# A change to a kernel

A Trainium2 kernel in raw Bass. Each change is traced through the code before it is run; then its result is given, and at the end why.

## The inputs

From the reference program:

~~~python
D_MODEL = 1024
BATCH = 1
SEQ = 256
DEPTH = 1
DEC_BATCH = 8
DEC_SEQ = 8
PAST_LEN = 1024
PAGE_SIZE = 128
N_META = 16
RMS_EPS = 1e-6
D_INNER = 2 * D_MODEL
SSD_HEADDIM = 64
SSD_HEADS = D_INNER // SSD_HEADDIM
SSD_GROUPS = 8
D_STATE = 128
CONV_W = 4
CONV_DIM = D_INNER + 2 * SSD_GROUPS * D_STATE
SSD_CHUNK = 128
ATTN_HEADS = 16
ATTN_KV_HEADS = 4
HEAD_DIM = 64
ATTN_REP = ATTN_HEADS // ATTN_KV_HEADS
ATTN_DIM = ATTN_HEADS * HEAD_DIM
KV_DIM = ATTN_KV_HEADS * HEAD_DIM
ATTN_SCALE = HEAD_DIM ** -0.5
Q_BLOCK = 128
FORGET_BIAS = 8.0
IN_DIM = D_INNER + CONV_DIM + SSD_HEADS + ATTN_DIM + 2 * KV_DIM + ATTN_HEADS + 2 * D_MODEL
N_EXPERT_GROUPS = 4
EXPERTS_PER_GROUP = 8
N_EXPERTS = N_EXPERT_GROUPS * EXPERTS_PER_GROUP
TOP_K = 2
D_EXPERT = 512
MOE_BLOCK = 128
kernel_name = 'hybrid_ssd_fox_hmoe_decoder_step'
~~~

The reference program's inputs, by name, type and shape:

~~~text
x_prompt: float32 [1, 256, 1024]
x_sample: float32 [8, 8, 1024]
cache_k: float32 [1, 80, 128, 4, 64]
cache_v: float32 [1, 80, 128, 4, 64]
cache_logf: float32 [1, 80, 128, 16]
state_ssm: float32 [1, 8, 32, 64, 128]
state_conv: float32 [1, 8, 3, 4096]
page_table: int32 [8, 8]
meta_tokens: float32 [16, 1024]
norm1_g: float32 [1, 1024]
w_in: float32 [1, 1024, 9776]
conv_w: float32 [1, 4, 4096]
conv_b: float32 [1, 4096]
dt_bias: float32 [1, 32]
a_log: float32 [1, 32]
d_skip: float32 [1, 32]
ssd_norm_g: float32 [1, 2048]
b_forget: float32 [1, 16]
w_ssd_br: float32 [1, 2048, 1024]
w_attn_br: float32 [1, 1024, 1024]
w_out: float32 [1, 1024, 1024]
norm2_g: float32 [1, 1024]
w_router_group: float32 [1, 1024, 4]
b_router_group: float32 [1, 4]
w_router_expert: float32 [1, 1024, 32]
b_router_expert: float32 [1, 32]
w_exp_gate: float32 [1, 32, 1024, 512]
w_exp_up: float32 [1, 32, 1024, 512]
w_exp_down: float32 [1, 32, 512, 1024]
final_norm_g: float32 [1024]
~~~

## The kernel

This version passes the check below. Parts that the changes do not touch are left out, as marked.

~~~python
import concourse.bass as bass
from concourse import mybir
from contextlib import ExitStack
F32 = mybir.dt.float32
I32 = mybir.dt.int32
U32 = mybir.dt.uint32
ALU = mybir.AluOpType
ACT = mybir.ActivationFunctionType
AX = mybir.AxisListType
P = 128
D = 1024
KT = D // P
# ... lines 13 to 24 left out
HP = 64
NH = 32
G = 8
N = 128
CONV_DIM = 4096
AH = 16
KVH = 4
HD = 64
PAST = 1024
PAGE = 128
NPG = PAST // PAGE
POOL = 80
C_Z, C_X, C_DT, C_Q, C_K, C_F, C_GS = 0, 2048, 6144, 6176, 7200, 7712, 7728
C_B = C_X + D_INNER
C_C = C_B + G * N
EPS = 1e-6
NEG = -1e30
NE = 32
DE = 512
BLK = 32
# ... lines 45 to 50 stand in the diff
    return ap.to_broadcast(list(shape))
def setup_phase(nc, A, S, sem):
    with ExitStack() as ctx:
        def tsb(name, shape, dt=F32):
            return ctx.enter_context(nc.sbuf_tensor(name, shape, dt))
        rows64 = tsb("param_rows", [64, P])
        convw_rows = tsb("convw_rows", [P, P])
        sc_rows = tsb("sc_rows", [P, 6, P])
        brow = tsb("brow", [P, 112])
        w_dt = tsb("w_dt", [P, KT, 32])
        w_kvf = tsb("w_kvf", [P, KT, 528])
        xsq = tsb("xsq", [P, D])
        xn = tsb("xn", [P, 3, D])
        ss = tsb("ss", [P, 4])
        small = tsb("small", [P, 3, 48])
        sp_e = tsb("sp_e", [P, 3, 48])
        sp_w = tsb("sp_w", [P, 3, 48])
        sp_l = tsb("sp_l", [P, 3, 48])
        sp_d = tsb("sp_d", [P, 3, 48])
        sp_z = tsb("sp_z", [P, 3, 48])
        dta_rep = tsb("dta_rep", [NS, NH, HP])
        a_neg = tsb("a_neg", [P, 32])
        ps = [ctx.enter_context(nc.psum_tensor(f"ps{i}", [P, 512], F32)) for i in range(8)]
# ... lines 74 to 109 left out
        def _(pool):
# ... lines 111 to 122 left out
            def keep(t, pattern, base, cm, fill=0.0, op=ALU.is_ge):
# ... lines 124 to 188 left out
        def _(v):
# ... lines 190 to 204 left out
            for t, r in enumerate(ROWS):
                for h in range(2):
                    v.wait_ge(tr_ps, 2 * t + h + 1)
                    v.tensor_tensor(S["xnT"][:, 4 * h:4 * h + 4, COL[t]:COL[t] + r],
                                    ps[2 * (t % 2) + h][:, :].rearrange("p (k c) -> p k c", c=P)[:, :, 0:r],
                                    bc(S["gcol"][:, 16 + 4 * h:20 + 4 * h].unsqueeze(2), [P, 4, r]),
# ... lines 211 to 228 left out
            v.tensor_scalar(sp_d[:, :, :], sp_w[:, :, :], 1.0, 1e-30, ALU.subtract, ALU.max)
            v.drain()
            v.reciprocal(sp_d[:, :, :], sp_d[:, :, :])
            v.tensor_scalar(sp_z[:, :, :], sp_w[:, :, :], 1.0, None, ALU.is_equal)
# ... lines 233 to 247 left out
            v.scalar_tensor_tensor(S["dta"][:, :, :], small[:, :, 0:32], -1.0,
                                   bc(a_neg[:, :].unsqueeze(1), [P, 3, 32]), ALU.mult, ALU.mult)
            v.drain()
            v.tensor_copy(dta_rep[:, :, :], bc(S["dta"][0:NS, 2, :].unsqueeze(2), [NS, NH, HP])).then_inc(dt_ok, 1)
# ... lines 252 to 255 left out
            v.tensor_copy(S["lf_rep"][:, :, :], bc(S["lf"][0:64, 2, :].unsqueeze(2), [64, 16, 8]))
# ... lines 257 to 331 left out
def ssd_phase(nc, A, S, sem):
    with ExitStack() as ctx:
        def tsb(name, shape, dt=F32):
            return ctx.enter_context(nc.sbuf_tensor(name, shape, dt))
# ... lines 336 to 356 left out
        ps = [ctx.enter_context(nc.psum_tensor(f"psg{i}", [P, 512], F32)) for i in range(8)]
# ... lines 358 to 364 left out
        ht_ps, ht_ev, st_ps, hp_ok, y_ps, y_raw, y_sqd, y_rs, y_n, yt_ps, yt_ev = (
            sem(n) for n in ("ht_ps", "ht_ev", "st_ps", "hp_ok", "y_ps", "y_raw", "y_sqd", "y_rs", "y_n", "yt_ps",
# ... lines 367 to 416 left out
        def _(pool):
# ... lines 418 to 422 left out
            with pool.Fori(0, G) as g:
                for t, r in enumerate(ROWS):
                    pool.tensor_tensor(r4[0:r, t, :].rearrange("k (h i) -> k h i", h=4)[:, :, 0:r],
                                       bc(le[t][0:r, 0:r].unsqueeze(1), [r, 4, r]),
                                       bc(S["dta"][0:r, t, bass.ds(4 * g, 4)].unsqueeze(2), [r, 4, r]),
# ... lines 428 to 447 left out
                for t, r in enumerate(ROWS):
                    pool.wait_ge(tok_ev, 3 * g + t + 1)
                    x4 = tok[0:r, t, 0:256].rearrange("k (h p) -> k h p", h=4)
                    for dst, by in ((xdt, S["dt"][0:r, t, bass.ds(4 * g, 4)]),
                                    (xw, S["w_end"][0:r, t, bass.ds(4 * g, 4)]),
                                    (dx, S["dskip"][0:r, bass.ds(4 * g, 4)])):
                        i = pool.tensor_tensor(dst[0:r, t, :].rearrange("k (h p) -> k h p", h=4), x4,
                                               bc(by.unsqueeze(2), [r, 4, HP]), ALU.mult)
                    i.then_inc(x_ok, 1)
                pool.tensor_tensor(bm[:, :, :], bc(tok[0:64, 2, 256:384].unsqueeze(1), [NS, NSEQ, N]),
                                   bc(S["seg8"][:, :].unsqueeze(2), [NS, NSEQ, N]), ALU.mult).then_inc(b_ok, 1)
# ... lines 459 to 466 left out
        def _(act):
# ... lines 468 to 504 left out
            def y_out(g):
                for h in range(2):
                    act.wait_ge(yt_ps, 2 * g + h + 1)
                    act.activation(S["yT"][:, bass.ds(2 * g + h, 1), :], ps[6 + h][:, 0:T].unsqueeze(1), ACT.Identity,
# ... lines 509 to 517 left out
        def _(v):
            v.sem_inc(hs_ev, 2)
            v.wait_ge(zero_ok, 1)
            with v.Fori(0, G) as g:
# ... lines 522 to 542 left out
                for t, r in enumerate(ROWS):
                    v.wait_ge(e4_ok, 3 * g + t + 1)
                    e = e4[0:r, t, :].rearrange("k (h i) -> k h i", h=4)[:, :, 0:r]
                    v.tensor_tensor(e, e, bc(cbm[0:r, t, 0:r].unsqueeze(1), [r, 4, r]), ALU.mult).then_inc(m_ok, 1)
                for t in range(3):
# ... lines 548 to 552 left out
                    else:
                        v.tensor_tensor(hp[:, t, :].rearrange("n (h p) -> n h p", h=4),
                                        hp[:, t - 1, :].rearrange("n (h p) -> n h p", h=4),
                                        bc(S["dec"][:, t, bass.ds(4 * g, 4)].unsqueeze(2), [P, 4, HP]), ALU.mult)
# ... lines 557 to 559 left out
                for t, r in enumerate(ROWS):
                    v.wait_ge(y_ps, 3 * g + t + 1)
                    if t == 0:
                        v.tensor_tensor(y[0:r, t, :], ps[4 + t][0:r, 0:256], dx[0:r, t, :], ALU.add)
                    else:
                        v.tensor_tensor(yo[0:r, t, :].rearrange("k (h p) -> k h p", h=4),
                                        ps[4 + t][0:r, 256:512].rearrange("k (h p) -> k h p", h=4),
                                        bc(S["eac"][0:r, t, bass.ds(4 * g, 4)].unsqueeze(2), [r, 4, HP]), ALU.mult)
# ... lines 568 to 578 left out
                for a in range(2):
                    v.tensor_tensor(hso[:, a, :, :], h0[:, a, :, :],
                                    bc(S["dec_s"][:, bass.ds(2 * g + a, 1), :].rearrange("p o s -> p (o s)")
                                       .unsqueeze(2), [P, NSEQ, N]), ALU.mult)
# ... lines 583 to 596 left out
        def _(pe):
# ... lines 598 to 607 left out
            def chunks(g):
# ... lines 609 to 650 left out
                for t, r in enumerate(ROWS):
# ... lines 652 to 667 left out
                    mm.then_inc(y_ps, 1)
# ... lines 669 to 711 left out
def attention_phase(nc, A, S, sem):
    with ExitStack() as ctx:
        def tsb(name, shape, dt=F32):
            return ctx.enter_context(nc.sbuf_tensor(name, shape, dt))
# ... lines 716 to 722 left out
        ptab = tsb("page_table", [1, NSEQ * NPG], I32)
# ... lines 724 to 735 left out
        ps = [ctx.enter_context(nc.psum_tensor(f"psa{i}", [P, 512], F32)) for i in range(4)]
# ... lines 737 to 769 left out
        def _(sp):
            sp.dma_start(ptab[:, :], A["page_table"].rearrange("(a s) b -> a (s b)", a=1)).then_inc(tab_in, 16)
            sp.wait_ge(tab_in, 16)
            def load_kv(s, half, wait):
                pages = [sp.value_load(ptab[0:1, bass.ds(s * NPG + b, 1)], min_val=0, max_val=POOL - 1)
# ... lines 775 to 777 left out
                for b, pg in enumerate(pages):
                    sp.dma_start(kpg[:, half, b, :].unsqueeze(1), ck[:, bass.ds(pg, 1), :]).then_inc(kv_half[half], 16)
                if wait:
                    sp.wait_ge(so_ps, s - 1)
                for b, pg in enumerate(pages):
                    sp.dma_start(vpg[:, half, b, :].unsqueeze(1), cv[:, bass.ds(pg, 1), :]).then_inc(kv_half[half], 16)
            with sp.Fori(0, NSEQ) as s:
                for b in range(NPG):
                    pg = sp.value_load(ptab[0:1, bass.ds(s * NPG + b, 1)], min_val=0, max_val=POOL - 1)
# ... lines 787 to 793 left out
        def _(pool):
# ... lines 795 to 803 left out
            pool.tensor_scalar(selfneg[:, :, :], S["self01"][:, :, :], 1.0, -NEG, ALU.subtract, ALU.mult)
            pool.drain()
            pool.wait_ge(q_blk, 16)
            with pool.Fori(0, NSEQ) as s:
# ... lines 808 to 811 left out
                pool.tensor_copy(scur[:, :].rearrange("k (h q) -> k h q", q=8),
                                 bc(idn[:, bass.ds(16 * s, 16)].unsqueeze(2), [P, 16, 8]))
# ... lines 814 to 817 left out
        def _(act):
# ... lines 819 to 837 left out
            def o_out(t):
                act.wait_ge(o_ps, t + 1)
                act.activation(S["oT"][:, bass.ds(t, 1), 0:256], ps[6][:, 0:256].unsqueeze(1), ACT.Copy)
                act.activation(S["oT"][:, bass.ds(t, 1), 320:336], ps[6][:, 256:272].unsqueeze(1),
# ... lines 842 to 870 left out
        def _(v):
# ... lines 872 to 881 left out
            with v.Fori(0, 8) as t:
                for g2 in range(2):
                    o = 64 - 64 * g2
                    h = head(t, g2)
                    v.tensor_scalar(qpad[o:o + 16, g2, :], bc(S["ones"][o:o + 16, 0:1], [16, T]),
# ... lines 887 to 893 left out
                for g2 in range(2):
# ... lines 895 to 902 left out
                    for c in range(3):
                        r, n = qrows[c], keys[c]
                        v.tensor_reduce(nm[0:r, 3 * g2 + c:3 * g2 + c + 1], sc[0:r, g2, c, 0:n], AX.X, ALU.max,
# ... lines 906 to 931 left out
            def seq(s, last, next_):
                v.wait_ge(ss_ps, s + 1)
                v.tensor_reduce(mx[:, 0:1], psc[:, :, :].rearrange("p a c -> p (a c)"), AX.X,
                                ALU.max).then_inc(cur_free, 1)
                v.tensor_reduce(mx[:, 1:2], ps[6][:, 0:NS], AX.X, ALU.max)
# ... lines 937 to 940 left out
                v.tensor_tensor(mx[:, 4:5], mx[:, 2:3], mx[:, 3:4], ALU.subtract).then_inc(m_ok2, 1)
# ... lines 942 to 1079 left out
def merge_phase(nc, A, S, sem):
    with ExitStack() as ctx:
        def tsb(name, shape, dt=F32):
            return ctx.enter_context(nc.sbuf_tensor(name, shape, dt))
# ... lines 1084 to 1093 left out
        ps = [ctx.enter_context(nc.psum_tensor(f"psm{i}", [P, 512], F32)) for i in range(8)]
# ... lines 1095 to 1106 left out
        def _(sp):
            def load(m, h):
                sp.dma_start(wm[h][:, 0:8, :], win[:, :, bass.ds(m * P + C_GS, P)]).then_inc(wg_half[h], 16)
                sp.dma_start(wm[h][:, 8:16, :], win[:, :, bass.ds(m * P + C_GS + D, P)]).then_inc(wg_half[h], 16)
                sp.dma_start(wm[h][:, 16:32, :], wsb[:, :, bass.ds(m * P, P)]).then_inc(wb_half[h], 16)
                for g2 in range(2):
                    for u in range(2):
                        sp.dma_start(wm[h][64 * g2:64 * g2 + 64, 32 + 4 * u:36 + 4 * u, :],
                                     wab[g2, :, u, :, bass.ds(m * P, P)]).then_inc(wb_half[h], 16)
            load(0, 0)
            load(1, 1)
# ... lines 1118 to 1123 left out
            with sp.Fori(1, 4) as i:
                for h in range(2):
                    sp.wait_ge(b_ps, 2 * i + h - 1)
                    load(2 * i + h, h)
            load_gate_up(sp, A, S, 0, 0, S["gate_up_in"][0])
            load_down(sp, A, S, 0, 0, S["down_in"][0])
# ... lines 1130 to 1150 left out
        def _(v):
            v.sem_inc(mix_used, 2)
            with v.Fori(0, 4) as i:
                for h in range(2):
# ... lines 1155 to 1162 left out
                    v.tensor_tensor(mixT[:, bass.ds(m, 1), :], mx_[h][:, 0, :].unsqueeze(1),
                                    mx_[h][:, 1, :].unsqueeze(1), ALU.add).then_inc(mix_ok, 1)
# ... lines 1165 to 1224 left out
                for k in range(KT):
                    mm = pe.matmul(ps[6][0:r, 64 * t:64 * t + 36], S["hnT"][:, k, COL[t]:COL[t] + r], wr[:, k, :],
                                   start=(k == 0), stop=(k == KT - 1))
            mm.then_inc(lg_ps, 1)
def route_phase(nc, A, S, sem):
    with ExitStack() as ctx:
        def tsb(name, shape, dt=F32):
            return ctx.enter_context(nc.sbuf_tensor(name, shape, dt))
        it32i, it32 = tsb("iota32_i", [P, 32], I32), tsb("iota32", [P, 32])
        itbi, itb = tsb("iota_blk_i", [1, NOVER], I32), tsb("iota_blk", [1, NOVER])
        lim, over = tsb("count_limits", [P, OVER_K]), tsb("over_limit", [P, 32, OVER_K])
        e32, late, far = tsb("first_slot", [P, 32]), tsb("late", [P, 3, 32]), tsb("late_slot", [P, 3, 32])
        g4, gm, eg, cand, cm = (tsb("g4", [P, 3, 4]), tsb("gmax", [P, 3]), tsb("g_exp", [P, 3, 4]),
                                tsb("cand", [P, 3, 32]), tsb("cmin", [P, 3]))
        og, pen = tsb("g_onehot", [P, 3, 4]), tsb("g_penalty", [P, 3, 4])
        el, l1, l2, oh = tsb("el", [P, 3, 32]), tsb("l1", [P, 3]), tsb("l2", [P, 3]), tsb("e_onehot", [P, 2, 3, 32])
        pg, dd, ee = tsb("p_group", [P, 3]), tsb("l_diff", [P, 3]), tsb("l_exp", [P, 3])
        mm_, rank, cnt, nb, pend, start = (tsb("pair_mask", [P, 3, 32]), tsb("rank", [P, 3, 32]), tsb("cnt", [P, 32]),
                                           tsb("n_blocks", [P, 32]), tsb("blocks_end", [P, 32]),
                                           tsb("blocks_start", [P, 32]))
# ... lines 1245 to 1250 stand in the diff
        @block.sync
        def _(sp):
            for e in (1, 2):
                load_gate_up(sp, A, S, e, e, S["gate_up_in"][e])
                load_down(sp, A, S, e, e, S["down_in"][e])
        @block.gpsimd
        def _(pool):
            pool.iota(it32i[:, :], pattern=[[1, 32]], base=0, channel_multiplier=0)
            pool.iota(itbi[:, :], pattern=[[1, NOVER]], base=0, channel_multiplier=0)
            pool.drain()
            pool.tensor_copy(it32[:, :], it32i[:, :])
            pool.tensor_copy(S["iota"][:, :], it32i[:, :])
# ... lines 1263 to 1268 stand in the diff
            act.wait_ge(gx, 1)
            act.activation(eg[:, :, :], g4[:, :, :], ACT.Exp).then_inc(ge, 1)
            act.wait_ge(lx, 1)
            act.activation(ee[:, :], dd[:, :], ACT.Exp).then_inc(le_, 1)
        @block.tensor
        def _(pe):
            pe.wait_ge(mk, 1)
            m = [mm_[0:r, t, :] for t, r in enumerate(ROWS)]
            o = S["ones"]
            pe.matmul(ps[0][:, 0:32], tri_lt[:, :], m[0], start=True, stop=True)
            pe.matmul(ps[0][:, 32:64], o[:, :], m[0], start=True, stop=False)
            pe.matmul(ps[0][:, 32:64], tri_lt[:, :], m[1], start=False, stop=True)
            pe.matmul(ps[0][0:80, 64:96], o[:, 0:80], m[0], start=True, stop=False)
            pe.matmul(ps[0][0:80, 64:96], o[:, 0:80], m[1], start=False, stop=False)
            pe.matmul(ps[0][0:80, 64:96], tri_lt[0:80, 0:80], m[2], start=False, stop=True)
            pe.matmul(ps[1][:, 0:32], o[:, :], m[0], start=True, stop=False)
            pe.matmul(ps[1][:, 0:32], o[:, :], m[1], start=False, stop=False)
            pe.matmul(ps[1][:, 0:32], o[0:80, :], m[2], start=False, stop=True).then_inc(rk_ps, 1)
        @block.vector
        def _(v):
            lg = S["lg"]
            b3 = lambda a, n: bc(a.unsqueeze(2), [P, 3, n])
            i32_ = bc(it32[:, :].unsqueeze(1), [P, 3, 32])
            v.tensor_reduce(gm[:, :], lg[:, :, 0:4], AX.X, ALU.max)
            v.drain()
            v.tensor_tensor(g4[:, :, :], lg[:, :, 0:4], b3(gm[:, :], 4), ALU.subtract).then_inc(gx, 1)
            v.tensor_tensor(og[:, :, :], lg[:, :, 0:4], b3(gm[:, :], 4), ALU.is_equal)
            v.wait_ge(io_ok, 1)
            def first(onehot, eq, n):
                v.drain()
                v.scalar_tensor_tensor(cand[:, :, 0:n], eq, -100.0, bc(it32[:, 0:n].unsqueeze(1), [P, 3, n]),
                                       ALU.mult, ALU.add)
                v.drain()
                v.tensor_reduce(cm[:, :], cand[:, :, 0:n], AX.X, ALU.min)
                v.drain()
                v.tensor_tensor(onehot, cand[:, :, 0:n], b3(cm[:, :], n), ALU.is_equal)
                v.drain()
            first(og[:, :, :], og[:, :, :], 4)
            v.tensor_scalar(pen[:, :, :], og[:, :, :], 1.0, -NEG, ALU.subtract, ALU.mult)
            v.tensor_tensor(el[:, :, :].rearrange("p t (g e) -> p t g e", g=4),
                            lg[:, :, 4:36].rearrange("p t (g e) -> p t g e", g=4),
                            bc(og[:, :, :].unsqueeze(3), [P, 3, 4, 8]), ALU.mult)
            v.drain()
            v.tensor_tensor(el[:, :, :].rearrange("p t (g e) -> p t g e", g=4),
                            el[:, :, :].rearrange("p t (g e) -> p t g e", g=4),
                            bc(pen[:, :, :].unsqueeze(3), [P, 3, 4, 8]), ALU.add)
            v.drain()
            v.tensor_reduce(l1[:, :], el[:, :, :], AX.X, ALU.max)
            v.drain()
            v.tensor_tensor(oh[:, 0, :, :], el[:, :, :], b3(l1[:, :], 32), ALU.is_equal)
# ... lines 1319 to 1321 left out
            v.tensor_reduce(l2[:, :], el[:, :, :], AX.X, ALU.max)
            v.drain()
            v.tensor_tensor(dd[:, :], l2[:, :], l1[:, :], ALU.subtract).then_inc(lx, 1)
            v.tensor_tensor(oh[:, 1, :, :], el[:, :, :], b3(l2[:, :], 32), ALU.is_equal)
            first(oh[:, 1, :, :], oh[:, 1, :, :], 32)
            v.tensor_tensor(mm_[:, :, :], oh[:, 0, :, :], oh[:, 1, :, :], ALU.add).then_inc(mk, 1)
            v.wait_ge(ge, 1)
            v.tensor_reduce(pg[:, :], eg[:, :, :], AX.X, ALU.add)
            v.wait_ge(le_, 1)
            v.drain()
            v.reciprocal(pg[:, :], pg[:, :])
            v.tensor_scalar(dd[:, :], ee[:, :], 1.0, None, ALU.add)
            v.drain()
            v.reciprocal(dd[:, :], dd[:, :])
            v.drain()
            v.tensor_tensor(S["topw"][:, :, 0], pg[:, :], dd[:, :], ALU.mult)
            v.drain()
            v.tensor_tensor(S["topw"][:, :, 1], S["topw"][:, :, 0], ee[:, :], ALU.mult)
            v.wait_ge(rk_ps, 1)
            v.memset(rank[:, :, :], 0.0)
            v.drain()
# ... lines 1343 to 1360 stand in the diff
            v.drain()
            v.tensor_tensor(far[:, :, :], late[:, :, :], bc(start[:, :].unsqueeze(1), [P, 3, 32]), ALU.mult)
            v.drain()
            v.tensor_tensor(rank[:, :, :], rank[:, :, :], far[:, :, :], ALU.add)
            v.drain()
            for j in range(2):
                v.tensor_tensor(tmp[:, :, :], oh[:, j, :, :], rank[:, :, :], ALU.mult)
                v.drain()
                v.tensor_reduce(S["slot"][:, :, j:j + 1], tmp[:, :, :], AX.X, ALU.add)
                v.drain()
            v.tensor_tensor(cmpb[:, :, :], bc(pend[0:1, :].unsqueeze(1), [1, NOVER, 32]),
                            bc(itb[:, :].unsqueeze(2), [1, NOVER, 32]), ALU.is_le)
            v.drain()
            v.tensor_reduce(bef[:, :], cmpb[:, :, :], AX.X, ALU.add)
# ... lines 1375 to 1380 stand in the diff
        eng.dma_start(S["w_gate_up"][h][:, j, :, :], A[w].rearrange("a e (p t) f -> p (a e) t f", p=P)[
            :, bass.ds(e, 1)].rearrange("p o t f -> p (o t) f")).then_inc(done, 16)
def load_down(eng, A, S, h, e, done):
    eng.dma_start(S["w_down"][h][:, :, :], A["w_exp_down"].rearrange("a e (p t) d -> p (a e) t d", p=P)[
        :, bass.ds(e, 1)].rearrange("p o t d -> p (o t) d")).then_inc(done, 16)
def moe_phase(nc, A, S, sem):
    with ExitStack() as ctx:
        def tsb(name, shape, dt=F32):
            return ctx.enter_context(nc.sbuf_tensor(name, shape, dt))
        w_gu, w_dn, gu_in, dn_in = S["w_gate_up"], S["w_down"], S["gate_up_in"], S["down_in"]
        rel, rel_o = tsb("slot_rel", [P, 3, 2]), tsb("slot_rel_spare", [P, 3, 2])
        eq = tsb("slot_eq", [P, 3, 2, BLK])
        sel = [tsb(f"block_rows{h}", [P, 3, BLK]) for h in range(2)]
        xg = [tsb(f"x_gathered{h}", [P, KT, BLK]) for h in range(2)]
        th, hg, hrow = tsb("h_tanh", [P, P]), tsb("h_gate", [P, P]), tsb("h_rows", [P, P])
        ht = tsb("h_t", [P, 4, BLK])
        yr = [tsb(f"y_block{h}", [P, 256]) for h in range(2)]
        row_i, row_s, row_so = tsb("row_iota", [P, 1], I32), tsb("row_slot", [P, 1]), tsb("row_slot_spare", [P, 1])
        srep = tsb("slot_and_w", [P, 2, 2, 3, P])
# ... lines 1400 to 1407 left out
        ph, py = [t[:, 0:256] for t in php], [t[:, 256:512] for t in php]
        sc = ctx.enter_context(nc.psum_tensor("scattered", [P, 4, 512], F32))
        (sel_ok, xr_ps, xt_ok, gu_ps, th_ok, ht_ok, y_ps, y_ev, rep_ok, bc_ps, ws_ok, row_ok, sa_ps, sb_ps, ea_ok, eb_ok,
         g_in, h_ok, sent) = (
            sem(n) for n in ("sel_ok", "xrow_ps", "xt_ok", "gu_ps", "hth_ok", "ht_ok", "yb_ps", "yb_ev", "slot_rep_ok",
                             "slot_bc_ps", "wsel_ok", "row_iota_ok", "scatter_a_ps", "scatter_b_ps", "added_a", "added_b",
                             "final_g_in", "h2_ok", "sent"))
        out_ok = sem("out_ok")
        (o_gu_in, o_dn_in, o_sel, o_xr, o_xt, o_gu, o_th, o_ht, o_y, o_ye, o_sa, o_ea, o_sb, o_eb) = (
            sem("spare_" + n) for n in ("gate_up_in", "down_in", "sel_ok", "xrow_ps", "xt_ok", "gu_ps",
                                        "th_ok", "ht_ok", "y_ps", "y_ev", "scatter_a", "added_a", "scatter_b", "added_b"))
        ssq, rs_ok = S["row_squares_ok"], S["row_rstd_ok"]
        block = ctx.enter_context(nc.Block())
        def blocks_of(eng):
            return eng.value_load(S["blk_e"][0:1, NOVER:NOVER + 1], min_val=NE, max_val=NBLK)
        def in_order(eng, nblk, body, spare):
            for b in range(UNROLL):
                body(b, b, 0)
            with eng.Fori(1, MAIN // UNROLL) as i:
                for u in range(UNROLL):
                    body(UNROLL * i + u, u, i)
# ... lines 1429 to 1447 stand in the diff
            with sp.Fori(0, NOVER) as o:
# ... lines 1449 to 1459 stand in the diff
            sp.wait_ge(out_ok, 2)
            sp.dma_start(yp[112:240, :], S["xtok"][:, 1, :]).then_inc(sent, 16)
            sp.wait_ge(out_ok, 3)
            sp.dma_start(A["y_s"].rearrange("a s d -> (a s) d"), S["xtok"][0:64, 2, :]).then_inc(sent, 16)
            sp.dma_start(yp[240:256, :], S["xtok"][64:80, 2, :]).then_inc(sent, 16)
            sp.wait_ge(sent, 64)
        @block.gpsimd
        def _(pool):
            for j in range(4):
# ... lines 1469 to 1475 stand in the diff
                pool.drain()
                pool.tensor_tensor(ss[0:r, t:t + 1], ss[0:r, t:t + 1], S["mhalf"][0:r, 0:1], ALU.pow).then_inc(rs_ok, 1)
        @block.scalar
        def _(act):
            nblk = blocks_of(act)
            def body(b, u, i):
                h = u % 2
                act.wait_ge(gu_ps, b + 1)
                act.activation(th[:, :], ph[h][:, 0:P], ACT.Tanh, scale=0.5).then_inc(th_ok, 1)
                act.wait_ge(y_ps, b + 1)
                act.activation(yr[h][:, :], py[h], ACT.Copy).then_inc(y_ev, 1)
            def spare(o):
                act.wait_ge(o_gu, o + 1)
                act.activation(th[:, :], ph[0][:, 0:P], ACT.Tanh, scale=0.5).then_inc(o_th, 1)
                act.wait_ge(o_y, o + 2)
# ... lines 1491 to 1497 stand in the diff
        @block.vector
# ... lines 1499 to 1505 stand in the diff
                                bc(S["iota"][:, :].unsqueeze(1), [P, 6, BLK]),
                                bc(r_[:, :, :].rearrange("p t j -> p (t j)").unsqueeze(2), [P, 6, BLK]),
                                ALU.is_equal)
                v.drain()
                v.tensor_tensor(sel[h][:, :, :], eq[:, :, 0, :], eq[:, :, 1, :], ALU.add).then_inc(done, 1)
                v.tensor_scalar(r_[:, :, :], r_[:, :, :], -float(BLK), None, ALU.add)
            def weigh(to, row, done):
                v.drain()
                for j in range(2):
                    v.scalar_tensor_tensor(sel2[:, j, :], sw_bc[:, j, :], row[:, 0:1], sw_bc[:, 2 + j, :],
                                           ALU.is_equal, ALU.mult)
                v.drain()
                v.tensor_tensor(to, sel2[:, 0, :], sel2[:, 1, :], ALU.add).then_inc(done, 1)
                v.tensor_scalar(row[:, :], row[:, :], float(BLK), None, ALU.add)
            def gathered(h, ready, n, done):
                v.wait_ge(ready, n)
                v.transpose(xg[h][:, :, :], px[:, 0:256].rearrange("p (s k) -> p k s", k=KT)).then_inc(done, 1)
            def hidden(h, done):
                v.scalar_tensor_tensor(hg[:, :], th[:, :], 1.0, ph[h][:, 0:P], ALU.add, ALU.mult)
                v.drain()
                v.scalar_tensor_tensor(hrow[:, :], hg[:, :], 0.5, ph[h][:, P:2 * P], ALU.mult, ALU.mult)
                v.drain()
                v.transpose(ht[:, :, :], hrow[:, :].rearrange("p (s k) -> p k s", k=4)).then_inc(done, 1)
            def add(t):
                r, c = ROWS[t], 256 * (t % 2)
                x = S["xtok"][0:r, t, :].rearrange("p (j d) -> p j d", j=4)
                return v.tensor_tensor(x, x, sc[0:r, :, c:c + 256], ALU.add)
            def add_a(ready, n, done):
                v.wait_ge(ready, n)
                add(0)
                add(1).then_inc(done, 1)
            def add_b(ready, n, done):
                v.wait_ge(ready, n)
                add(2).then_inc(done, 1)
            def body(b, u, i):
                h = u % 2
# ... lines 1542 to 1548 stand in the diff
                    v.tensor_copy(sw_bc, sc[:, :, 0:T])
# ... lines 1550 to 1564 stand in the diff
                pick(0, rel_o, o_sel)
                weigh(wsel_o[:, :], row_so, o_sel)
                gathered(1, o_xr, o + 1, o_xt)
                v.wait_ge(o_th, o + 1)
                hidden(0, o_ht)
                add_a(o_sa, o + 1, o_ea)
                add_b(o_sb, o + 1, o_eb)
            pick(0, rel, sel_ok)
            for q, src in enumerate((S["slot"], S["topw"])):
                for j in range(2):
                    v.tensor_copy(srep[:, q, j, :, :], bc(src[:, :, j:j + 1], [P, 3, P])).then_inc(rep_ok, 1)
# ... lines 1576 to 1585 stand in the diff
                v.wait_ge(rs_ok, 6 + t + 1)
                x = S["xtok"][0:r, t, :]
                v.scalar_tensor_tensor(x, x, ss[0:r, t:t + 1], fg[0:r, :], ALU.mult, ALU.mult).then_inc(out_ok, 1)
        @block.tensor
        def _(pe):
            nblk = blocks_of(pe)
            def gather_rows(h, done):
                for t, r in enumerate(ROWS):
                    for j in range(4):
                        mm = pe.matmul(px[32 * j:32 * j + 32, 0:256], sel[h][0:r, t, :],
                                       S["hn"][0:r, t, 256 * j:256 * j + 256], start=(t == 0), stop=(t == 2))
                mm.then_inc(done, 1)
            def gate_up(h, x, w, done):
                for k in range(KT):
                    for j in range(4):
                        mm = pe.matmul(ph[h][32 * j:32 * j + 32, :], xg[x][:, k, :],
                                       w_gu[w][:, :, k, P * j:P * j + P], start=(k == 0), stop=(k == KT - 1))
                mm.then_inc(done, 1)
            def down(h, w, done):
                for k in range(4):
                    for j in range(4):
                        mm = pe.matmul(py[h][32 * j:32 * j + 32, :], ht[:, k, :],
                                       w_dn[w][:, k, 256 * j:256 * j + 256], start=(k == 0), stop=(k == 3))
                mm.then_inc(done, 1)
            def scatter(h, tiles, done, by=None):
                for t in tiles:
                    r, c = ROWS[t], 256 * (t % 2)
                    for j in range(4):
                        q = slice(32 * j, 32 * j + 32)
                        mm = pe.matmul(sc[0:r, j, c:c + 256], (wsel[h] if by is None else by)[q, COL[t]:COL[t] + r], yr[h][q, :],
# ... lines 1616 to 1628 stand in the diff
                    pe.wait_ge(rep_ok, 4)
                    for q in range(2):
                        for j in range(2):
                            for t, r in enumerate(ROWS):
# ... lines 1633 to 1648 stand in the diff
                    pe.wait_ge(y_ev, b + 1)
                    pe.wait_ge(ws_ok, b + 1)
                    pe.wait_ge(eb_ok, b)
                    scatter(h, (0, 1), sa_ps)
                    pe.wait_ge(ea_ok, b + 1)
                    scatter(h, (2,), sb_ps)
            def spare(o):
                pe.wait_ge(o_sel, 2 * o + 2)
# ... lines 1657 to 1666 stand in the diff
                scatter(0, (2,), o_sb, wsel_o)
                pe.wait_ge(o_eb, o + 1)
            pe.wait_ge(sel_ok, 1)
            gather_rows(0, xr_ps)
            in_order(pe, nblk, body, spare)
def build_layer(nc, A):
    with ExitStack() as ctx:
        S = {}
        def sem(name):
            return ctx.enter_context(nc.semaphore(name))
        def sb(name, shape, dt=F32, stack=ctx):
            S[name] = stack.enter_context(nc.sbuf_tensor(name, shape, dt))
        for name, shape in (("ident", [P, P]), ("ones", [P, P]), ("mhalf", [P, 4]), ("gcol", [P, 32]),
                            ("xtok", [P, 3, D]), ("yT", [P, 16, T]), ("topw", [P, 3, 2]), ("slot", [P, 3, 2]),
# ... lines 1681 to 1686 stand in the diff
        S["gate_up_in"] = [sem(f"gate_up_in{h}") for h in range(3)]
        S["down_in"] = [sem(f"down_in{h}") for h in range(3)]
        with ExitStack() as front:
            sb("tri_le", [P, P], stack=front)
            sb("stretch", [P, KT * (T + 768)], stack=front)
            S["xnT"] = S["stretch"][:, 0:KT * T].rearrange("p (k t) -> p k t", k=KT)
            wg = S["stretch"][:, KT * T:KT * (T + 768)]
            S["w_group"] = wg.rearrange("p (k c) -> p k c", k=KT)
            S["oT"] = wg[:, 0:8 * T].rearrange("p (k t) -> p k t", k=8)
            S["mixT"] = wg[:, 8 * T:16 * T].rearrange("p (k t) -> p k t", k=KT)
            S["hnT"] = S["xnT"]
            with ExitStack() as mixers:
                for name, shape in (
                        ("tri_gt", [P, P]), ("tri_le2", [80, 80]), ("tri_gt2", [80, 80]),
                        ("tailrow", [80, P]), ("seg8", [NS, 8]), ("mask_d", [P, 256]), ("mask_t", [16, 336]),
                        ("self01", [NS, NSEQ, P]), ("conv_wh", [P, 4, 32]), ("conv_bh", [P, 32]),
                        ("sc_t", [P, NSEQ, 3, 32]), ("k", [P, 3, 256]), ("v", [P, 3, 256]),
                        ("kT", [P, 2, T]), ("lf", [P, 3, 16]), ("c_q", [P, 3, 16]), ("ncT", [16, T]),
                        ("lf_rep", [NS, 16, 8]), ("dt", [P, 3, 32]), ("dta", [P, 3, 32]), ("eac", [P, 3, 32]),
                        ("w_end", [P, 3, 32]), ("dec", [P, 3, 32]), ("dec_s", [P, 16, 8]), ("dskip", [P, 32])):
                    sb(name, shape, stack=mixers)
# ... lines 1708 to 1715 left out
            with ExitStack() as experts:
                sb("lg", [P, 3, 36], stack=experts)
                sb("rbias", [P, 36], stack=experts)
                S["w_gate_up"] = [experts.enter_context(nc.sbuf_tensor("w_gate_up0", [P, 2, KT, DE], F32))]
                S["w_down"] = [experts.enter_context(nc.sbuf_tensor("w_down0", [P, DE // P, D], F32))]
                merge_phase(nc, A, S, sem)
                S["w_gate_up"].append(experts.enter_context(nc.sbuf_tensor("w_gate_up1", [P, 2, KT, DE], F32)))
                S["w_down"].append(experts.enter_context(nc.sbuf_tensor("w_down1", [P, DE // P, D], F32)))
                S["w_gate_up"].append(S["stretch"][:, 0:2 * KT * DE].rearrange("p (j k f) -> p j k f", j=2, k=KT))
                S["w_down"].append(experts.enter_context(nc.sbuf_tensor("w_down2", [P, DE // P, D], F32)))
# ... lines 1726 to 1751 left out
~~~

## The check

Each version is built for the chip and then run in the instruction-level simulator with its race detector on. The run must end, and the outputs must be finite and agree with the reference within bounds. A version can fail by a data race, a semaphore race, a deadlock, NaN or inf, wrong values, a read of memory that it has not written, or a refusal by the build. The simulator fills memory that was never written with NaN and refuses most reads of bytes that still belong to an earlier tile.

## Change 1, to the kernel above

~~~diff
--- before.py
+++ after.py
@@ -45,6 +45,8 @@
 NOVER = 20
 NBLK = NE + NOVER
 UNROLL = 6
+FULL = 4
+NSEQ_BLK = NE + 1
 MAIN = 24
 OVER_K = (T - 1) // BLK
 def bc(ap, shape):
@@ -1245,6 +1247,10 @@
         tmp, cmpb, bef, tri_lt = (tsb("slot_tmp", [P, 3, 32]), tsb("blk_cmp", [1, NOVER, 32]), tsb("blk_e_f", [1, NOVER]),
                                   tsb("tri_lt", [P, P]))
         ps = [ctx.enter_context(nc.psum_tensor(f"psr{i}", [P, 512], F32)) for i in range(2)]
+        pos0, at_full = tsb("first_slot_f", [P, 32]), tsb("at_full", [P, 32])
+        cntm, fcand, fmin, fone, shift = (tsb("cnt_movable", [P, 32]), tsb("full_cand", [P, 32]), tsb("full_min", [P, 1]),
+                                          tsb("full_onehot", [P, 32]), tsb("full_shift", [P, 1]))
+        room, orow = tsb("rows_of_expert", [P, 32]), tsb("order_f", [1, NE])
         io_ok, gx, ge, lx, le_, mk, rk_ps = (sem(n) for n in ("iotas", "g_in", "g_exp_ok", "l_in", "l_exp_ok",
                                                                      "mask_ok", "rank_ps"))
         block = ctx.enter_context(nc.Block())
@@ -1263,6 +1269,14 @@
             pool.tensor_copy(itb[:, :], itbi[:, :])
             pool.tensor_scalar(lim[:, :], it32i[:, 0:OVER_K], float(BLK), BLK + 0.5, ALU.mult, ALU.add)
             pool.tensor_scalar(e32[:, :], it32i[:, :], float(BLK), None, ALU.mult)
+            pool.memset(at_full[:, :], 0.0)
+            pool.memset(pos0[:, :], float(BLK))
+            pool.drain()
+            pool.memset(at_full[:, FULL:FULL + 1], 1.0)
+            pool.memset(pos0[:, 0:FULL + 1], 0.0)
+            pool.drain()
+            pool.tensor_tensor(e32[:, :], e32[:, :], pos0[:, :], ALU.add)
+            pool.drain()
             pool.tensor_tensor(tri_lt[:, :], S["tri_le"][:, :], S["ident"][:, :], ALU.subtract).then_inc(io_ok, 1)
         @block.scalar
         def _(act):
@@ -1343,18 +1357,41 @@
             v.tensor_copy(rank[:, 0:2, :], ps[0][:, 0:64].rearrange("p (t e) -> p t e", t=2))
             v.tensor_copy(rank[0:80, 2, :], ps[0][0:80, 64:96])
             v.tensor_copy(cnt[:, :], ps[1][:, 0:32])
-            v.drain()
+            v.tensor_copy(cntm[:, :], ps[1][:, 0:32])
+            v.drain()
+            v.memset(cntm[:, 0:3], -1.0)
+            v.drain()
+            v.tensor_reduce(fmin[:, :], cntm[:, :], AX.X, ALU.max)
+            v.drain()
+            v.tensor_scalar(fone[:, :], cntm[:, :], fmin[:, 0:1], None, ALU.is_equal)
+            v.drain()
+            v.scalar_tensor_tensor(fcand[:, :], fone[:, :], -100.0, it32[:, :], ALU.mult, ALU.add)
+            v.drain()
+            v.tensor_reduce(fmin[:, :], fcand[:, :], AX.X, ALU.min)
+            v.drain()
+            v.tensor_scalar(fone[:, :], fcand[:, :], fmin[:, 0:1], None, ALU.is_equal)
+            v.drain()
+            v.scalar_tensor_tensor(cnt[:, :], fone[:, :], -float(BLK), cnt[:, :], ALU.mult, ALU.add)
+            v.tensor_scalar(room[:, :], fone[:, :], float(BLK), float(BLK), ALU.mult, ALU.add)
+            v.tensor_tensor(fcand[:, :], fone[:, :], e32[:, :], ALU.mult)
+            v.drain()
+            v.tensor_reduce(shift[:, :], fcand[:, :], AX.X, ALU.add)
             v.tensor_tensor(over[:, :, :], bc(cnt[:, :].unsqueeze(2), [P, 32, OVER_K]),
                             bc(lim[:, :].unsqueeze(1), [P, 32, OVER_K]), ALU.is_gt)
-            v.tensor_scalar(late[:, :, :], rank[:, :, :], BLK - 0.5, None, ALU.is_gt)
             v.drain()
             v.tensor_reduce(nb[:, :], over[:, :, :], AX.X, ALU.add)
+            v.tensor_scalar(shift[:, :], shift[:, :], -float(BLK * FULL), None, ALU.add)
+            v.tensor_tensor(fcand[:, :], at_full[:, :], fone[:, :], ALU.subtract)
+            v.tensor_tensor(late[:, :, :], rank[:, :, :], bc(room[:, :].unsqueeze(1), [P, 3, 32]), ALU.is_ge)
             v.drain()
             v.tensor_tensor_scan(pend[:, :], S["ones"][:, 0:32], nb[:, :], 0.0, ALU.mult, ALU.add)
+            v.scalar_tensor_tensor(e32[:, :], fcand[:, :], shift[:, 0:1], e32[:, :], ALU.mult, ALU.add)
             v.drain()
             v.tensor_tensor(start[:, :], pend[:, :], nb[:, :], ALU.subtract)
             v.drain()
-            v.tensor_scalar(start[:, :], start[:, :], float(BLK), float(NE * BLK - BLK), ALU.mult, ALU.add)
+            v.tensor_scalar(start[:, :], start[:, :], float(BLK), float(NSEQ_BLK * BLK), ALU.mult, ALU.add)
+            v.drain()
+            v.tensor_tensor(start[:, :], start[:, :], room[:, :], ALU.subtract)
             v.drain()
             v.tensor_tensor(start[:, :], start[:, :], e32[:, :], ALU.subtract)
             v.tensor_tensor(rank[:, :, :], rank[:, :, :], bc(e32[:, :].unsqueeze(1), [P, 3, 32]), ALU.add)
@@ -1375,6 +1412,11 @@
             v.drain()
             v.tensor_scalar(S["blk_e"][:, 0:NOVER], bef[:, :], float(NE - 1), None, ALU.min)
             v.tensor_scalar(S["blk_e"][:, NOVER:NOVER + 1], pend[0:1, NE - 1:NE], float(NE), None, ALU.add)
+            v.tensor_scalar(fmin[:, :], fmin[:, :], 100.0 - FULL, None, ALU.add)
+            v.drain()
+            v.scalar_tensor_tensor(orow[:, :], fcand[0:1, :], fmin[0:1, 0:1], it32[0:1, :], ALU.mult, ALU.add)
+            v.drain()
+            v.tensor_copy(S["order"][:, :], orow[:, :])
             v.tensor_scalar(S["blk_e"][:, NOVER + 1:NOVER + 2], pend[0:1, NE - 1:NE], 1.0, None, ALU.add)
 def load_gate_up(eng, A, S, h, e, done):
     for j, w in enumerate(("w_exp_gate", "w_exp_up")):
@@ -1429,19 +1471,22 @@
             with eng.Fori(0, NOVER) as o:
                 with eng.If(o + NE < nblk):
                     spare(o)
-            for b in range(MAIN, NE):
+            for b in range(MAIN, NSEQ_BLK):
                 body(b, b % UNROLL, b // UNROLL)
         @block.sync
         def _(sp):
             nblk = blocks_of(sp)
             sp.dma_start(fg[:, :], A["final_norm_g"].partition_broadcast(P)).then_inc(g_in, 16)
-            def load(b):
-                sp.wait_ge(gu_ps, b - 2)
-                load_gate_up(sp, A, S, b % 3, b, gu_in[b % 3])
-                sp.wait_ge(y_ps, b - 2)
-                load_down(sp, A, S, b % 3, b, dn_in[b % 3])
-            for b in range(3, MAIN + 2):
-                load(b)
+            def expert(p):
+                return sp.value_load(S["order"][0:1, p:p + 1], min_val=0, max_val=NE - 1)
+            def load(p, e):
+                past = p - 2 + (p - 3 >= FULL)
+                sp.wait_ge(gu_ps, past)
+                load_gate_up(sp, A, S, p % 3, e, gu_in[p % 3])
+                sp.wait_ge(y_ps, past)
+                load_down(sp, A, S, p % 3, e, dn_in[p % 3])
+            for p in range(3, MAIN + 1):
+                load(p, expert(p))
             sp.wait_ge(gu_ps, MAIN)
             sp.wait_ge(y_ps, MAIN)
             sp.sem_inc(o_y, 1)
@@ -1449,11 +1494,13 @@
                 with sp.If(o + NE < nblk):
                     e = sp.value_load(S["blk_e"][0:1, bass.ds(o, 1)], min_val=0, max_val=NE - 1)
                     sp.wait_ge(o_y, o + 1)
-                    load_gate_up(sp, A, S, 2, e, o_gu_in)
-                    load_down(sp, A, S, 2, e, o_dn_in)
+                    load_gate_up(sp, A, S, 1, e, o_gu_in)
+                    load_down(sp, A, S, 1, e, o_dn_in)
+            e = expert(MAIN + 1)
             sp.wait_ge(o_y, sp.value_load(S["blk_e"][0:1, NOVER + 1:NOVER + 2], min_val=1, max_val=NOVER + 1))
-            for b in range(MAIN + 2, NE):
-                load(b)
+            load(MAIN + 1, e)
+            for p in range(MAIN + 2, NE):
+                load(p, expert(p))
             yp = A["y_p"].rearrange("a s d -> (a s) d")
             sp.wait_ge(out_ok, 1)
             sp.dma_start(yp[0:112, :], S["xtok"][16:128, 0, :]).then_inc(sent, 16)
@@ -1469,7 +1516,7 @@
                 pool.iota(row_i[32 * j:32 * j + 32, :], pattern=[[0, 1]], base=0, channel_multiplier=1)
             pool.drain()
             pool.tensor_copy(row_s[:, :], row_i[:, :])
-            pool.tensor_scalar(row_so[:, :], row_i[:, :], float(NE * BLK), None, ALU.add).then_inc(row_ok, 1)
+            pool.tensor_scalar(row_so[:, :], row_i[:, :], float(NSEQ_BLK * BLK), None, ALU.add).then_inc(row_ok, 1)
             for t, r in enumerate(ROWS):
                 pool.wait_ge(ssq, 6 + t + 1)
                 pool.tensor_scalar(ss[0:r, t:t + 1], ss[0:r, t:t + 1], 1.0 / D, EPS, ALU.mult, ALU.add)
@@ -1491,7 +1538,7 @@
                 act.activation(yr[0][:, :], py[0], ACT.Copy).then_inc(o_ye, 1)
             in_order(act, nblk, body, spare)
             for t, r in enumerate(ROWS):
-                act.wait_ge(*((h_ok, 1), (ea_ok, NE), (h_ok, 2))[t])
+                act.wait_ge(*((h_ok, 1), (ea_ok, NSEQ_BLK), (h_ok, 2))[t])
                 act.activation(xsq[0:r, :], S["xtok"][0:r, t, :], ACT.Square,
                                accum_out=ss[0:r, t:t + 1]).then_inc(ssq, 1)
                 act.drain()
@@ -1499,7 +1546,7 @@
         def _(v):
             nblk = blocks_of(v)
             v.tensor_copy(rel[:, :, :], S["slot"][:, :, :])
-            v.tensor_scalar(rel_o[:, :, :], S["slot"][:, :, :], -float(NE * BLK), None, ALU.add)
+            v.tensor_scalar(rel_o[:, :, :], S["slot"][:, :, :], -float(NSEQ_BLK * BLK), None, ALU.add)
             def pick(h, r_, done):
                 v.drain()
                 v.tensor_tensor(eq[:, :, :, :].rearrange("p t j c -> p (t j) c"),
@@ -1542,7 +1589,7 @@
                 static = isinstance(b, int)
                 v.wait_ge(th_ok, b + 1)
                 hidden(h, ht_ok)
-                if not (static and b == NE - 1):
+                if not (static and b == NSEQ_BLK - 1):
                     gathered(1 - h, xr_ps, b + 2, xt_ok)
                 if static and b == 0:
                     v.wait_ge(bc_ps, 1)
@@ -1550,15 +1597,15 @@
                     v.drain()
                     v.wait_ge(row_ok, 1)
                     weigh(wsel[0], row_s, ws_ok)
-                elif not (static and b == NE - 1):
+                elif not (static and b == NSEQ_BLK - 1):
                     add_a(sa_ps, b, ea_ok)
-                if not (static and b >= NE - 2):
+                if not (static and b >= NSEQ_BLK - 2):
                     pick(h, rel, sel_ok)
-                if not (static and b in (0, NE - 1)):
+                if not (static and b in (0, NSEQ_BLK - 1)):
                     add_b(sb_ps, b, eb_ok)
-                if not (static and b == NE - 1):
+                if not (static and b == NSEQ_BLK - 1):
                     weigh(wsel[1 - h], row_s, ws_ok)
-                if static and b == NE - 2:
+                if static and b == NSEQ_BLK - 2:
                     add_a(sa_ps, b + 1, ea_ok)
                     add_b(sb_ps, b + 1, eb_ok)
             def spare(o):
@@ -1576,10 +1623,10 @@
             gathered(0, xr_ps, 1, xt_ok)
             pick(1, rel, sel_ok)
             in_order(v, nblk, body, spare)
-            v.wait_ge(sa_ps, NE)
+            v.wait_ge(sa_ps, NSEQ_BLK)
             add(0).then_inc(h_ok, 1)
             add(1).then_inc(ea_ok, 1)
-            v.wait_ge(sb_ps, NE)
+            v.wait_ge(sb_ps, NSEQ_BLK)
             add(2).then_inc(h_ok, 1)
             v.wait_ge(g_in, 16)
             for t, r in enumerate(ROWS):
@@ -1616,13 +1663,15 @@
                                        start=True, stop=True)
                 mm.then_inc(done, 1)
             def body(b, u, i):
-                h, w = u % 2, u % 3
+                h = u % 2
                 static = isinstance(b, int)
-                late = static and b >= NE - 2
+                past = 0 if static and b <= FULL else 1
+                w, n = (u - past) % 3, 2 * i + (u - past) // 3
+                late = static and b >= NSEQ_BLK - 2
                 pe.wait_ge(xt_ok, b + 1)
-                pe.wait_ge(gu_in[w], 64 * i + 32 * (u // 3) + 32)
+                pe.wait_ge(gu_in[w], 32 * n + 32)
                 gate_up(h, h, w, gu_ps)
-                if not (static and b == NE - 1):
+                if not (static and b == NSEQ_BLK - 1):
                     pe.wait_ge(sel_ok, b + 2)
                     gather_rows(1 - h, xr_ps)
                 if static and b == 0:
@@ -1633,16 +1682,16 @@
                                 mm = pe.matmul(sc[:, 2 * q + j, COL[t]:COL[t] + r], srep[0:r, q, j, t, :],
                                                S["ident"][0:r, 0:r], start=True, stop=True)
                     mm.then_inc(bc_ps, 1)
-                elif not (static and b == NE - 1):
+                elif not (static and b == NSEQ_BLK - 1):
                     pe.wait_ge(y_ev, b)
                     pe.wait_ge(ws_ok, b)
                     if not (static and b == 1):
                         pe.wait_ge(eb_ok, b - 1)
                     scatter(1 - h, (0, 1), sa_ps)
                 pe.wait_ge(ht_ok, b + 1)
-                pe.wait_ge(dn_in[w], 32 * i + 16 * (u // 3) + 16)
+                pe.wait_ge(dn_in[w], 16 * n + 16)
                 down(h, w, y_ps)
-                if not (static and b in (0, NE - 1)):
+                if not (static and b in (0, NSEQ_BLK - 1)):
                     pe.wait_ge(ea_ok, b)
                     scatter(1 - h, (2,), sb_ps)
                 if late:
@@ -1657,10 +1706,10 @@
                 gather_rows(0, o_xr)
                 pe.wait_ge(o_xt, o + 1)
                 pe.wait_ge(o_gu_in, 32 * o + 32)
-                gate_up(0, 1, 2, o_gu)
+                gate_up(0, 1, 1, o_gu)
                 pe.wait_ge(o_ht, o + 1)
                 pe.wait_ge(o_dn_in, 16 * o + 16)
-                down(0, 2, o_y)
+                down(0, 1, o_y)
                 pe.wait_ge(o_ye, o + 1)
                 scatter(0, (0, 1), o_sa, wsel_o)
                 pe.wait_ge(o_ea, o + 1)
@@ -1681,6 +1730,7 @@
                             ("iota", [P, BLK])):
             sb(name, shape)
         sb("blk_e", [1, NOVER + 2], I32)
+        sb("order", [1, NE], I32)
         S["hn"] = S["yT"][:, :, :].rearrange("p k t -> p (k t)")[:, 0:3 * D].rearrange("p (t d) -> p t d", t=3)
         for name in ("pool_passed", "row_squares_ok", "row_rstd_ok", "w_channels_in", "w_z_in"):
             S[name] = sem(name)
~~~

### Trace

1. The hunks in order.
- Constants: `FULL = 4`, `NSEQ_BLK = 33`.
- Route: nine new SBUF tiles (`pos0`, `at_full`, `cntm`, `fcand`, `fmin`, `fone`, `shift`, `room`, `orow`).
- Route gpsimd: builds `at_full` and `pos0`, and adds `pos0` to `e32`.
- Route vector: finds the fullest expert, lowers its `cnt`, widens its `room`, swaps its `e32` entry, moves `late`, changes `start`, and later writes `S["order"]`.
- Moe `in_order`: tail to block 32.
- Moe sync: loads by position through `order`; spares use weight slot 1.
- Moe gpsimd, scalar and vector: `NE` becomes `NSEQ_BLK` in offsets, last-block tests and final waits.
- Moe tensor: new `w`, `n`; spare slot 1.
- `build_layer`: `order`, [1, 32] I32.

2. Gpsimd setup. `at_full` is filled with 0 and `pos0` with 32; after a drain come `at_full[:, 4:5] = 1` and `pos0[:, 0:5] = 0`; after another drain `e32 += pos0`. Each overwrite is behind a drain, and each core touches only its own partitions. So `e32[e] = 32e` for e up to 4 and `32e + 32` from 5. Vector reads these only after `v.wait_ge(io_ok, 1)`, and `io_ok` rides on the later `tri_lt` instruction, after one more drain. Closed.

3. Fullest expert. `cntm` is a copy of `ps[1]`, drained, then columns 0 to 2 become -1. The maximum is at least 0, so the winner f is at least 3. `fone` marks ties; `fcand = -100*fone + it32`; the minimum is f - 100; `fone` becomes one-hot at the lowest tied index. There is a drain before every dependent read. This matters because the Trainium skill's Vector engine page says that the pipeline's own flush does not make a same-engine read after write safe. All pairs here have an explicit `v.drain()`. `fmin` is overwritten by the second reduction only after its reader has drained.

4. The block after that: `cnt` loses 32 at f, `room` is 64 at f and 32 elsewhere, `fcand = fone * e32`; drain; `shift = sum(fcand) = e32[f]`, while `over` reads the drained `cnt`; drain; `shift -= 128`, `fcand = at_full - fone`, `late = rank >= room`; drain; `e32 += fcand * shift`. The second write of `fcand` comes after the reduction that reads the first one has drained. `late` reads `rank` (drained) and `room` (drained).

Values for f = 10: `e32[10] = 352`, `shift = 224`, so `e32[4] = 128 + 224 = 352` and `e32[10] = 352 - 224 = 128`. For f = 4, `fcand` is zero everywhere and nothing moves. For f = 3: `shift = 96 - 128 = -32`, so `e32[4] = 96` and `e32[3] = 128`. Correct swap.

5. Do spare slots agree? For a late pair the slot is `rank + e32 + (32*first + 33*32 - room - e32)`, which is `33*32 + 32*first + rank - room`. With f at rank 64 and first = 0 this is 1056, the first spare row. The last sequential slot is `e32[31] + 31 = 1024 + 31 = 1055`, in block 32. The spare offsets `row_so` and `rel_o` also use 33*32. `start` has a drain between scaling, subtracting `room` and subtracting `e32`. For f with 70 tokens, `cnt` is 38, above 32.5, so `nb = 1`, and ranks 64 to 69 are late. Consistent. With 20 tokens, `cnt = -12` gives `nb = 0`.

6. `order`. `fmin` becomes f - 100 + 96 = f - 4; drain; `orow = fcand * fmin + it32`. At index 4 this is f; at f it is 4; elsewhere it is identity. `fcand` still holds `at_full - fone`, because no printed line rewrites it. Positions 0 to 2 hold experts 0 to 2, matching `load_gate_up(sp, A, S, e, e, ...)` for e = 1, 2 and slot 0's load in merge. The copy to I32 follows a drain and the values are whole. `order` belongs to the layer's stack, so it outlives route, and sync reads it only in the following `nc.Block()`. `S["blk_e"]` also has its last write just before that boundary; the text of the boundary itself is not printed.

7. Weight slots. PE: b = 0 to 4 static has `past = 0`, position b. b = 5: `w = 4 % 3 = 1`, `n = 1`, so it waits for `gu_in[1] >= 64`, position 4 again. Loop i = 1, u = 0 (b = 6): `w = (-1) % 3 = 2`, `n = 2 - 1 = 1`; position 5 is slot 2, round 1. i = 3, u = 5 (b = 23): `w = 1`, `n = 7`; position 22 is 3*7 + 1. b = 32: u = 2, i = 5, `w = 1`, `n = 10`; position 31 is 3*10 + 1. All agree.

8. Is a slot overwritten while block 5 still reads it? Position 7 takes slot 1; `past = 7 - 2 + 1 = 6`, so `gu_ps >= 6` and `y_ps >= 6`, which means blocks 0 to 5 are through. Position 6: `past = 4`, slot 0, previous owner position 3 is block 3. Position 8: `past = 7`, previous owner position 5 is block 6. No overlap. Each wait on `gu_in[w]` or `dn_in[w]` covers all DMA increments issued to that semaphore so far, and the next load is issued only after that wait has passed, so no mixed increments.

9. Around the spares. Sync loads positions 3 to 24. Position 24 needs 23 completions; blocks 0 to 23 run before the spares, so it does not block. Then `gu_ps, y_ps >= 24` frees slot 1 (position 22, block 23). Slots 2 and 0 hold positions 23 and 24 for blocks 24 and 25. Spares load and read slot 1 throughout: `load_gate_up(sp, A, S, 1, e, o_gu_in)` against `gate_up(0, 1, 1, o_gu)` and `down(0, 1, o_y)`. `load(25)` into slot 1 waits for `o_y` at count + 1. Position 26 needs 25 completions and takes slot 2. Block 26 needs position 25, already sent. No cycle.

10. Tail counts. `sel_ok`: two initial picks plus bodies 0 to 30 give 33; block 31's gather needs `b + 2 = 33`. `xt_ok`: one initial plus bodies 0 to 31 give 33. `ws_ok`: one extra at b = 0 plus bodies 0 to 31 give 33; late block 32 needs 33. `ea_ok`: bodies 1 to 31, one more at b = 31, so 32, then the final `add(1)` makes 33, what scalar waits for. `eb_ok`: 31 plus 1 is 32, what PE's block 32 needs. `sa_ps` and `sb_ps`: blocks 0 to 30 through the normal path and 31, 32 through `late`, 33 each. Late block 31 has h = 1 and 32 has h = 0; `scatter(h, ...)` follows h.

11. Does the vector's early addition at b = 31 hang? It waits for `sa_ps >= 32`, which PE issues in the late part of body 31 after `ws_ok >= 32` and `eb_ok >= 31`. Vector supplies both earlier in the same body. It closes.

12. Legality. The new vector operands start at partition 0, so the two-quadrant hazard does not apply. Pointer scalars are F32 [P, 1], and [1, 1] for `orow`. No gpsimd operand is in PSUM. Space growth is about 1 KiB. Sync now takes 29 more `value_load` results, each used with `bass.ds(e, 1)`, a form the spare loads already need. How the builder recycles their registers is not printed; that remains the unresolved point.

13. Weighing. Slot numbers, the swap, weight rounds and tail counts all agree. The riskiest new access is the reuse of slot 1 by block 5 before position 7's load, closed by `past = p - 2 + (p - 3 >= FULL)`. No fault was found; the remaining doubt is the build's handling of the added register loads. The forecast is a pass.

Verdict before the run: it passes the check (chance of passing: 83 in 100).

### Result

The version passed the check. It also gave the right result on a Trainium2 chip.

## Why change 1 passed

A near version failed with a data race:

~~~text
RaceCondition: Single-core race (core 0)
READ(full_shift) without proper synchronization with prior op WRITE(full_shift) which is DVE instruction #857, but this READ is only synchronized with DVE instructions through #856.
Prior Instruction I-3973 : DVE TensorReduce out=[dt.float32@full_shift_set:[[1, 128], [1, 1]]] in=[dt.float32@full_cand_set:[[32, 128], [1, 32]]] op=AluOpType.add axis=AxisListType.X 
[cut]
~~~

From that version to this one:

~~~diff
--- before.py
+++ after.py
@@ -1379,7 +1379,7 @@
             v.tensor_tensor(over[:, :, :], bc(cnt[:, :].unsqueeze(2), [P, 32, OVER_K]),
                             bc(lim[:, :].unsqueeze(1), [P, 32, OVER_K]), ALU.is_gt)
+            v.drain()
+            v.tensor_reduce(nb[:, :], over[:, :, :], AX.X, ALU.add)
             v.tensor_scalar(shift[:, :], shift[:, :], -float(BLK * FULL), None, ALU.add)
-            v.drain()
-            v.tensor_reduce(nb[:, :], over[:, :, :], AX.X, ALU.add)
             v.tensor_tensor(fcand[:, :], at_full[:, :], fone[:, :], ALU.subtract)
             v.tensor_tensor(late[:, :, :], rank[:, :, :], bc(room[:, :].unsqueeze(1), [P, 3, 32]), ALU.is_ge)
@@ -1478,6 +1478,7 @@
             nblk = blocks_of(sp)
             sp.dma_start(fg[:, :], A["final_norm_g"].partition_broadcast(P)).then_inc(g_in, 16)
-            def load(p):
-                e = sp.value_load(S["order"][0:1, p:p + 1], min_val=0, max_val=NE - 1)
+            def expert(p):
+                return sp.value_load(S["order"][0:1, p:p + 1], min_val=0, max_val=NE - 1)
+            def load(p, e):
                 past = p - 2 + (p - 3 >= FULL)
                 sp.wait_ge(gu_ps, past)
@@ -1486,5 +1487,5 @@
                 load_down(sp, A, S, p % 3, e, dn_in[p % 3])
             for p in range(3, MAIN + 1):
-                load(p)
+                load(p, expert(p))
             sp.wait_ge(gu_ps, MAIN)
             sp.wait_ge(y_ps, MAIN)
@@ -1496,7 +1497,9 @@
                     load_gate_up(sp, A, S, 1, e, o_gu_in)
                     load_down(sp, A, S, 1, e, o_dn_in)
+            e = expert(MAIN + 1)
             sp.wait_ge(o_y, sp.value_load(S["blk_e"][0:1, NOVER + 1:NOVER + 2], min_val=1, max_val=NOVER + 1))
-            for p in range(MAIN + 1, NE):
-                load(p)
+            load(MAIN + 1, e)
+            for p in range(MAIN + 2, NE):
+                load(p, expert(p))
             yp = A["y_p"].rearrange("a s d -> (a s) d")
             sp.wait_ge(out_ok, 1)
~~~

The place where it could most easily have broken is the run of small DVE steps on `shift`. `v.tensor_reduce(shift[:, :], fcand[:, :], AX.X, ALU.add)` writes it, the `over` comparison follows, then `v.drain()`, and only then does `v.tensor_scalar(shift[:, :], shift[:, :], -float(BLK * FULL), None, ALU.add)` read it. A further drain precedes the use of `shift[:, 0:1]` as pointer scalar in the update of `e32`.

In the near version the subtraction stood before that drain. The message names the pair's first half, I-3973, the DVE TensorReduce into `full_shift`, as instruction #857, with the read synchronized only through #856. The reading instruction is cut; it is likely this `tensor_scalar`. The `over` instruction between them does not count as synchronization for the checker.

The deciding rule comes from the message, and the Vector engine page supports it: the pipeline flush does not make a same-engine read after write safe. That page also measured that one intervening DVE op removed the stale read, so harm to the near version on a chip is doubtful and not run.

The other risks are held by the agreed spare base of 33 blocks and by `past = p - 2 + (p - 3 >= FULL)`.

The trace in hindsight. The forecast was right. Step 4 decided it: it lists reduction, `over`, drain, then `shift -= 128`, which is the order the near version lacked. The closing step names slot 1's reuse as riskiest instead.

Step 11 is false in one part: "Vector supplies both earlier in the same body". `ws_ok` has one extra increment at block 0, so it stands at 32 after body 30; only the 31st `eb_ok` comes from body 31. The conclusion of no hang holds.

The doubt in step 12 about registers for the 29 `value_load` calls is settled by the build. Step 6 relied on an unprinted block boundary.

To carry over. When a change adds a chain of small DVE instructions, check that a drain, or a wait that covers the write, stands between each write and its read, even where an unrelated instruction lies between: the race detector did not accept that instruction as synchronization here.
